# A change to a kernel

A Trainium2 kernel in Tile. Each change is traced through the code before it is run; then its result is given, and at the end why.

## The inputs

From the reference program:

~~~python
D_MODEL = 1024
BATCH = 1
SEQ = 1024
DEPTH = 1
N_META = 16
D_CONV = D_MODEL
CONV_WIDTH = 31
HG_HEADS = 8
HG_DK = 128
HG_DV = D_MODEL // HG_HEADS
D_HK = HG_HEADS * HG_DK
D_HV = HG_HEADS * HG_DV
CHUNK = 64
EPS = 1e-6
SPLIT_SIZES = (D_CONV, D_CONV, D_CONV, D_HK, D_HK, D_HV, D_HV, D_MODEL, D_MODEL)
D_IN = D_CONV * 3 + D_HK * 2 + D_HV * 2 + D_MODEL * 2
_first_inputs = first_inputs
_narrow_inputs = first_inputs
LEFT_CHUNKS = 8
BAND = (LEFT_CHUNKS + 1) * CHUNK
ATT_HEAD_DIM = 64
ATT_HEADS = D_MODEL // 128
ATT_WIDTH = ATT_HEADS * ATT_HEAD_DIM
REL_CLIP = 128
CONV_CH = D_MODEL // 4
CONV_K = 3
SG_WIDTH = D_MODEL // 4
SG_GROUPS = 4
SG_GROUP_DIM = SG_WIDTH // SG_GROUPS
SG_BLOCK = 128
GROUP_DIM = 64
MIX_WIDTH = ATT_WIDTH + CONV_CH + SG_WIDTH
N_GROUPS = MIX_WIDTH // GROUP_DIM
IN_WIDTH = 3 * ATT_WIDTH + 3 * CONV_CH + 2 * SG_WIDTH
D_FF = 4 * D_MODEL
_first_inputs_2 = second_inputs
_narrow_inputs_2 = second_inputs
D_MIX = D_MODEL
OFF_Q = 0
def setup_inputs(seed=0):
    out = dict(first_inputs(seed))
    for name, value in second_inputs(seed + 1).items():
        if name != "x":
            out[name + "_2"] = value
    for name, value in third_inputs(seed + 2).items():
        if name != "x":
            out[name + "_3"] = value
    return out
def setup_inputs(seed=0):
    import zlib
    import numpy as np
    out = dict(_drawn_inputs(seed))
    spreads = {}
    factors = {'rel_bias_2': 2.765}
    for name, (base, spread) in spreads.items():
        noise = np.random.default_rng([zlib.crc32(name.encode()), seed]).standard_normal(out[name].shape)
        drawn = base * np.exp(spread * noise) if base else spread * noise
        out[name] = __import__('jax').numpy.asarray(drawn.astype(out[name].dtype))
    for name, factor in factors.items():
        out[name] = (out[name] * factor).astype(out[name].dtype)
    return out
~~~

## The kernel

This version passes the check below. Parts that the changes do not touch are left out, as marked.

~~~python
from contextlib import ExitStack
import numpy as np
import concourse.bass as bass
from concourse import mybir
F32 = mybir.dt.float32
F32R = mybir.dt.float32r
I32 = mybir.dt.int32
AF = mybir.ActivationFunctionType
ALU = mybir.AluOpType
AX = mybir.AxisListType
PSUM = bass.MemoryType.PSUM
DRAM = bass.MemoryType.DRAM
T = 1024
NM = 16
TM = T + NM
KT = 8
OPS = ("P1", "P2", "P5", "P6", "P7", "P4", "P3")
HALF = 512
XA = NM + HALF
SLOT = 4 * (14 + TM)
WN = 8 * 264
WSPLIT = 4
WIDE = 2
ALPHA = 2.0 ** 0.25
T2 = ((0, HALF), (HALF, HALF))
NEG = -1e30
VEC_SIZES = (
# ... lines 28 to 32 left out
VECS = {}
NV = 0
# ... lines 35 to 37 left out
class Body:
    def __init__(self, ctx, tc, ins, out):
# ... lines 40 to 42 left out
        self.const = e(tc.tile_pool(name="const", bufs=1))
        self.wp = e(tc.tile_pool(name="wp", bufs=2))
        self.hs = e(tc.tile_pool(name="hs", bufs=8))
        self.dr = e(tc.tile_pool(name="dr", bufs=1, space=DRAM))
        self.psd = e(tc.tile_pool(name="psd", bufs=4, space=PSUM))
        self.pss = e(tc.tile_pool(name="pss", bufs=4, space=PSUM))
        self.wk = e(tc.tile_pool(name="wk", bufs=2))
        nc = self.nc
        c = self.const
        self.vecs = c.tile([128, NV], F32, name="vecs")
        self.ones = c.tile([128, 128], F32, name="ones")
        nc.vector.memset(self.ones, 1.0)
        self.eps6 = c.tile([128, 1], F32, name="eps6")
        nc.vector.memset(self.eps6, 1e-6)
        self.eps5 = c.tile([128, 1], F32, name="eps5")
        nc.vector.memset(self.eps5, 1e-5)
        self.one1 = c.tile([128, 1], F32, name="one1")
        nc.vector.memset(self.one1, 1.0)
    def phase(self, name, bufs=2):
        self.end_phase()
        self.ph = ExitStack()
        self.pw = self.ph.enter_context(self.tc.tile_pool(name="pw" + name, bufs=bufs))
        return self.pw
    def end_phase(self):
        if getattr(self, "ph", None) is not None:
            self.ph.close()
        self.ph = None
    def hp(self):
        return self.tc.high_priority(3000)
    def vec(self, name, j=None, n=1):
        o, k = VECS[name]
        if j is None:
            return self.vecs[:, o:o + k]
        return self.vecs[:, o + j:o + j + n]
    def slot(self, shape, dt=F32, name="slot"):
        return self.hs.tile(shape, dt, tag="slot", name=name)
    def halves(self, name, dt=F32):
        return [self.slot([128, KT, HALF], dt, name=f"{name}{j}") for j in range(2)]
    def wload(self, parts=1):
        ap = self.wq.pop(0)
        n = ap.shape[-1]
        raw = self.wp.tile([128, WN], F32, tag="wraw", name="wraw", bufs=1)[:, :n]
        for o in range(0, n, n // parts):
            self.nc.sync.dma_start(out=raw[:, o:o + n // parts], in_=ap[:, o:o + n // parts])
        return raw, *(self.wp.tile([128, WN], F32R, tag=tag, name=tag)[:, :n] for tag in ("whi", "wlo"))
    def wsplit(self, w, parts=range(WSPLIT)):
        n = w[0].shape[-1] // WSPLIT
        for o in parts:
            self.split(*(a[:, n * o:n * o + n] for a in w))
    def wnext(self, priority=400):
        if not self.wq:
            return
        with self.tc.high_priority(priority):
            w = self.wload()
            self.wsplit(w)
        self.wready.append(w[1:])
    def wget(self, ahead=True):
        if not self.wready:
            self.wnext()
        r = self.wready.pop(0)
        if ahead:
            self.wnext()
        return r
    def split(self, src, hi, lo):
        self.nc.scalar.copy(out=hi, in_=src)
        self.nc.vector.tensor_tensor(out=lo, in0=src, in1=hi.bitcast(F32), op=ALU.subtract)
    def mm3(self, ps, w, x, first, last):
        mm = self.nc.tensor.matmul
        mm(ps, w[0], x[0], start=first, stop=False)
        mm(ps, w[0], x[1], start=False, stop=False)
        mm(ps, w[1], x[0], start=False, stop=last)
    def psum_d(self):
        return self.psd.tile([128, 512], F32, tag="d", name="psd")
    def psum_s(self):
        return self.pss.tile([128, 512], F32, tag="s", name="pss")
    def dense(self, w, f, x, t0=0, n=HALF, kt=KT, ks=None):
        ps = self.psum_d()[:, :n]
        v = [a.rearrange("p (f k c) -> p f k c", k=kt, c=128) for a in w]
        ks = list(ks or range(kt))
        for k in ks:
            y = x(k) if callable(x) else [a[:, k] for a in x]
            self.mm3(ps, [a[:, f, k] for a in v], [a[:, t0:t0 + n] for a in y], k == ks[0], k == ks[-1])
        return ps
    def dense_tok(self, w, x, t0, n=128):
        nf = w[0].shape[-1] // 8
        ps = self.psum_d()[:n, :nf]
        if nf == 256:
            v = [a.rearrange("p (f k c) -> p k f c", k=KT, c=128) for a in w]
        else:
            v = [a.rearrange("p (k c) -> p k c", k=KT) for a in w]
        for k in range(KT):
            self.mm3(ps, [a[:, k, t0:t0 + n] for a in x], [a[:, k] for a in v], k == 0, k == KT - 1)
        return ps
    def colsum(self, src, lhsT=None):
        ps = self.psum_s()[:, :src.shape[-1]]
        self.nc.tensor.matmul(ps, self.ones if lhsT is None else lhsT, src, start=True, stop=True)
        return ps
    def rstd(self, dst, src, scale, eps):
        self.nc.scalar.activation(out=dst, in_=src, func=AF.Sqrt, scale=scale, bias=eps[:dst.shape[0]])
        self.nc.vector.reciprocal(out=dst, in_=dst)
        return dst
    def t(self, tag="t", n=512, dt=F32):
        return self.wk.tile([128, XA], dt, tag=tag, name=tag, bufs=1 if tag == "acc" else 2)[:, :n]
    def p(self, tag, n=TM, **kw):
        return self.pw.tile([128, n], F32, tag=tag, name=tag, **kw)
    def squares(self, c, scale=None, tag="acc"):
        V, S = self.nc.vector, self.nc.scalar
# ... lines 150 to 160 left out
    def columns(self, acc):
        n = acc.shape[-1]
        ps = self.psum_s()
        for i, t in enumerate(range(0, n, 128)):
            m = min(128, n - t)
            self.nc.tensor.matmul(ps[:m, i:i + 1], acc[:, t:t + m], self.ones[:, 0:1], start=True, stop=True)
        return ps[:, 0:i + 1]
    def row(self, col, n=None):
        n = n or 128 * col.shape[-1]
        ps = self.psum_s()[:, :n]
        for i, t in enumerate(range(0, n, 128)):
            m = min(128, n - t)
            self.nc.tensor.matmul(ps[:, t:t + m], col[:m, i:i + 1].to_broadcast([m, 128]), self.ident[:m, :m], start=True, stop=True)
        return ps
    def head_wide(self, col):
        wide = self.t("r")
        self.nc.scalar.copy(out=wide.rearrange("p (m c) -> p m c", c=64), in_=col.unsqueeze(2).to_broadcast([128, 8, 64]))
        return wide
    def head_rows(self, wide):
        ps = self.psum_s()
        for m in range(4):
            c = slice(128 * m, 128 * m + 128)
            self.nc.tensor.matmul(ps[:, c], wide[:, c], self.ident, start=True, stop=True)
        return ps
    def col(self):
        return self.wk.tile([128, 4], F32, tag="col", name="col", bufs=8)
    def split_scaled(self, src, scale, hi, lo):
        self.nc.scalar.activation(out=hi, in_=src, func=AF.Copy, scale=scale)
        self.nc.vector.scalar_tensor_tensor(out=lo, in0=src, scalar=scale, in1=hi.bitcast(F32), op0=ALU.mult, op1=ALU.subtract)
    def layernorm_T(self, c, eps, tag="t"):
        V, S = self.nc.vector, self.nc.scalar
        acc = self.t("acc")
        V.tensor_tensor(out=acc, in0=c(0), in1=c(1), op=ALU.add)
        for k in range(2, KT):
            V.tensor_tensor(out=acc, in0=acc, in1=c(k), op=ALU.add)
        mu = self.col()
        S.activation(out=mu, in_=self.columns(acc), func=AF.Copy, scale=1.0 / 1024)
        mu = self.row(mu)
        acc = self.t("acc")
        for k in range(KT):
            V.tensor_tensor(out=c(k), in0=c(k), in1=mu, op=ALU.subtract)
            sq = acc if k == 0 else self.t(tag)
            S.activation(out=sq, in_=c(k), func=AF.Square)
# ... lines 204 to 208 left out
    def split_halves(self, src, name, shape=None):
        Y = []
        for hf in range(2):
            y = [self.slot([128, KT, HALF], F32R, name=f"{name}{hf}{j}") for j in range(2)]
            for k in range(KT):
                self.split(src(hf, k), y[0][:, k], y[1][:, k])
            Y.append(y)
        return Y
    def order(self):
        i = self.i
        W = i["w_in"]
        ga, gb, gz, gq, gf, gi, gr, gmc, gmr = range(9)
        o = []
        for p in range(4):
            o += [W[g, p] for g in (gf, gq, gi, gb, ga, gmc, gmr)]
        for g in (gr, gz):
            o += [W[g, p] for p in range(4)]
# ... lines 226 to 229 left out
        W = i["w_in_2"]
# ... lines 231 to 237 left out
    def run(self):
        nc = self.nc
        self.x0 = [self.slot([128, KT, n], name="xf") for n in (XA, HALF)]
        self.ident = self.const.tile([128, 128], F32, name="ident")
        def load(hf, u):
            n = self.x0[hf].shape[-1] // 2
            for k in range(0, KT, 4):
                t = XA * hf + n * u
                nc.sync.dma_start(out=self.x0[hf][:, k:k + 4, n * u:n * u + n], in_=self.i["xT"][:, k:k + 4, t:t + n])
        with self.hp():
            o = VECS["lb0"][0]
            nc.sync.dma_start(out=self.vecs[:, o:o + 16], in_=self.i["vecs"][:, o:o + 16])
            load(0, 0)
            nc.sync.dma_start(out=self.ident, in_=self.i["ident"])
            self.lb = self.bounds()
            self.wq, self.wready = self.order(), []
            self.w0 = self.wload(2)
            self.wready.append(self.w0[1:])
        load(0, 1)
        for j in (slice(0, o), slice(o + 16, NV)):
            nc.sync.dma_start(out=self.vecs[:, j], in_=self.i["vecs"][:, j])
        load(1, 0)
        load(1, 1)
        H = self.block1()
        self.block3(*self.block2(H))
        self.end_phase()
    def out_proj(self, Y, w_name, ks, res, alpha, post, start=None, each=None):
        V = self.nc.vector
        H, kept = [], {}
        for hf in range(2):
            h = self.slot([128, KT, HALF], name=f"H{hf}")
            if start is not None:
                start(hf)
            for p in (2, 3, 1, 0) if hf else range(4):
                w = kept[p] if p in kept else self.wget(hf == 1 or p < 3)
                if hf == 0 and p > 1:
                    kept[p] = w
                for j in range(2):
                    kt = 2 * p + j
                    xr = self.t("xr")
                    with self.hp():
                        self.nc.gpsimd.dma_start(out=xr, in_=res(hf, kt))
                    ps = self.dense(w, j, Y[hf], ks=ks)
                    with self.hp():
                        if alpha is None:
                            V.tensor_tensor(out=h[:, kt], in0=ps, in1=xr, op=ALU.add)
                        else:
                            V.scalar_tensor_tensor(out=h[:, kt], in0=xr, scalar=alpha, in1=ps, op0=ALU.mult, op1=ALU.add)
                    if each is not None:
                        each(hf, kt, h[:, kt])
                if hf == 1 and p == 2:
                    self.wnext()
            if post is not None:
                post(hf, h)
            H.append(h)
        return H
    def mlp_up(self, B, H, up, late=None):
        nc = self.nc
        V, S, PE = nc.vector, nc.scalar, nc.tensor
        self.phase("m", 1)
        hd = self.dr.tile([128, 4, 7, 4, HALF], F32, name="hd")
        def quarters(tag):
            t = self.p(tag, 4 * HALF)
            return [t[:, HALF * j:HALF * j + HALF] for j in range(4)]
        def activate(dst, src=None):
            S.activation(out=dst, in_=dst if src is None else src, func=AF.Relu)
            S.activation(out=dst, in_=dst, func=AF.Square)
            return dst
        def store(p, name, src):
            nc.gpsimd.dma_start(out=hd[:, p // 4, OPS.index(name), p % 4], in_=src)
        def sums(p, b11, b12, b21, b22):
            t2, t3, t4 = quarters("v")[:3]
            V.tensor_tensor(out=t3, in0=b22, in1=b12, op=ALU.subtract)
            V.tensor_tensor(out=b12, in0=b12, in1=b11, op=ALU.subtract)
            V.tensor_tensor(out=t2, in0=b22, in1=b12, op=ALU.subtract)
            V.tensor_tensor(out=t4, in0=b21, in1=t2, op=ALU.subtract)
            for name, x in (("P7", t3), ("P5", b12), ("P6", t2), ("P4", t4)):
                store(p, name, x)
        ws = [self.wget(), self.wget(False)]
        hid = {}
        for hf in range(2):
            if hf:
                (b11, b21), (b12, b22) = ([h[:, 4 * kh:4 * kh + 4] for kh in range(2)] for h in H)
                TT = [self.slot([128, 2, 4, HALF], F32R, name=f"T{j}") for j in range(1, 3)]
                t3, t4 = (quarters(tag) for tag in "vs")
                sub = lambda o, x, y: V.tensor_tensor(out=o, in0=x, in1=y, op=ALU.subtract)
                for k in range(4):
                    sub(t3[k], b22[:, k], b12[:, k])
                    sub(b11[:, k], b12[:, k], b11[:, k])
                    self.split(b11[:, k], TT[0][:, 0, k], TT[0][:, 1, k])
                for k in range(4):
                    sub(b11[:, k], b22[:, k], b11[:, k])
                    self.split(b11[:, k], TT[1][:, 0, k], TT[1][:, 1, k])
                    sub(t4[k], b21[:, k], b11[:, k])
                if late is not None:
                    late()
                TT += [self.slot([128, 2, 4, HALF], F32R, name=f"T{j}") for j in range(3, 5)]
                for t, o in ((t3, TT[2]), (t4, TT[3])):
                    for k in range(4):
                        self.split(t[k], o[:, 0, k], o[:, 1, k])
            for p in range(2):
                for j in range(2):
                    ps = self.dense(ws[p], j, lambda k: [B[hf][k // 4][:, x, k % 4] for x in range(2)])
                    with self.hp():
                        h = hid[j, hf, p] = activate(self.t((("t", "r"), ("xr", "acc"))[hf][j]), ps)
                        if (j, hf) != (0, 1):
                            store(p, {(0, 0): "P1", (1, 0): "P2", (1, 1): "P3"}[j, hf], h)
                if hf:
                    sums(p, *(hid[j, x, p] for j in range(2) for x in range(2)))
        T1, T2, T3, T4 = TT
        (B11, B21), (B12, B22) = B
        moving = {"P1": B11, "P2": B21, "P3": B22, "P4": T4, "P5": T1, "P6": T2, "P7": T3}
        NS = 14
        seq = [(n, name) for n in range(NS) for name in OPS]
        st = [{} for _ in range(NS)]
        ring = []
        def load(n):
            if n < NS:
                raw = self.wp.tile([128, WN], F32, tag="wraw", name="wraw", bufs=1)[:, :2048]
                nc.sync.dma_start(out=raw, in_=self.i[up][2 + n])
                st[n]["A"] = {(f + 1, k + 1): raw[:, 1024 * f + 512 * k:1024 * f + 512 * k + 512] for f in range(2) for k in range(2)}
        def prepare(i):
            n, name = seq[i]
            z = st[n]
            if i % 2 == 0:
                tag = ("whi", "wlo")[i // 2 % 2]
                ring.append(self.wp.tile([128, WN], F32R, tag=tag, name=tag)[:, :2048].rearrange("p (o x c) -> p o x c", o=2, x=2))
            op = z[name] = ring[-1][:, i % 2]
            A = z["A"]
            def combine(key, x, y, o, dst=None):
                if key == "S" and dst is None:
                    z["t"] = quarters("s")
                z[key] = z["t"].pop(0) if dst is None else dst
                V.tensor_tensor(out=z[key], in0=x, in1=y, op=o)
            if name == "P5":
                combine("S", A[2, 1], A[2, 2], ALU.add)
            elif name == "P6":
                combine("S", z["S"], A[1, 1], ALU.subtract, z["S"])
            elif name == "P7":
                combine("S3", A[1, 1], A[2, 1], ALU.subtract)
            elif name == "P3":
                combine("S4", A[1, 2], z["S"], ALU.subtract)
            src = {"P1": A[1, 1], "P2": A[1, 2], "P3": z.get("S4"), "P4": A[2, 2], "P5": z.get("S"), "P6": z.get("S"),
                   "P7": z.get("S3")}[name]
            self.split(src, op[:, 0], op[:, 1])
            if name == "P3":
                load(n + 1)
        def product(i):
# ... lines 386 to 392 left out
            def add(dst, src, ps=ps):
                V.tensor_tensor(out=dst, in0=ps, in1=src, op=ALU.add)
                return dst
            with self.hp():
                if name == "P1":
                    z["P1s"] = self.t("r")
                    S.copy(out=z["P1s"], in_=ps)
                elif name == "P2":
                    z["B11"] = activate(add(self.t("t"), z["P1s"]))
                    store(n + 2, "P1", z["B11"])
                elif name == "P5":
                    z["P5s"] = ps
# ... lines 405 to 417 left out
                sums(n + 2, z["B11"], z["B12"], z["B21"], z["B22"])
        AHEAD = 6
        load(0)
        for i in range(-AHEAD, len(seq)):
            if i + AHEAD < len(seq):
                with self.tc.high_priority(200):
                    prepare(i + AHEAD)
            if i >= 0:
                product(i)
        return hd
    def mlp_down(self, hd, res, alpha, down, done, tokens=False, step=None):
        nc = self.nc
        V, S = nc.vector, nc.scalar
        H, saved = [], []
        groups = (("P1",), ("P5", "P4"), ("P6", "P7"), ("P2",), ("P3",))
        blocks = {"P1": (0,), "P5": (2, 3), "P6": (0, 2), "P2": (1,), "P3": (1,)}
        seq = [(g, name, c) for g in groups for c in range(4) for name in g]
        A, ops, banks = {}, {}, {}
        def fetch(i):
            g, name, c = seq[i]
            if name != g[0]:
                return
            t = A[g, c] = self.slot([128, 2, 4 * HALF], name="A")
            for j, x in enumerate(blocks[name]):
                nc.sync.dma_start(out=t[:, j], in_=down[c, x])
        def prepare(i):
            g, name, c = seq[i]
            raw = self.p("s" if i % 2 or not i else "v", 4 * HALF)
            nc.gpsimd.dma_start(out=raw.rearrange("p (k t) -> p k t", k=4), in_=hd[:, c, OPS.index(name)])
            x = self.slot([128, 2, 4, HALF], F32R, name="Bx")
            w = [self.wp.tile([128, WN], F32R, tag=tag, name=tag)[:, :4 * HALF] for tag in ("whi", "wlo")]
            t = A[g, c]
            if name == "P5" and c % 2 == 0:
                saved.append(self.slot([128, 2, 4 * HALF], name="S"))
            s = saved[c // 2][:, c % 2] if saved else None
            dst, a, b, o = {"P5": (s, t[:, 0], t[:, 1], ALU.add), "P6": (s, s, t[:, 0], ALU.subtract),
                            "P7": (t[:, 0], t[:, 0], t[:, 1], ALU.subtract), "P3": (t[:, 0], t[:, 0], s, ALU.subtract),
                            "P4": (t[:, 1], None, None, None)}.get(name, (t[:, 0], None, None, None))
            xs = [y.rearrange("p k t -> p (k t)") for y in (x[:, 0], x[:, 1])]
            for k in range(0, 4, WIDE):
                u = slice(HALF * k, HALF * (k + WIDE))
                if a is not None:
                    V.tensor_tensor(out=dst[:, u], in0=a[:, u], in1=b[:, u], op=o)
                self.split(dst[:, u], w[0][:, u], w[1][:, u])
                self.split(raw[:, u], *(y[:, u] for y in xs))
            ops[i] = w, x
        def add(dst, x, y):
            V.tensor_tensor(out=dst, in0=x, in1=y, op=ALU.add)
        def residual(dst, src, hf, fh, m):
            i, j = (hf, fh) if tokens else (fh, hf)
            xr = self.t("xr")
            nc.gpsimd.dma_start(out=xr, in_=res[:, 4 * i + m, HALF * j:HALF * j + HALF])
            V.scalar_tensor_tensor(out=dst, in0=xr, scalar=alpha, in1=src, op0=ALU.mult, op1=ALU.add)
        def evacuate(name, m, ps):
            c12, c11, c22, c21 = (h[:, m] for h in H)
            with self.hp():
                if name == "P1":
                    S.copy(out=c12, in_=ps)
                    residual(c11, ps, 0, 0, m)
# ... lines 477 to 487 left out
                elif name == "P3":
                    add(c12, ps, c12)
                    done(1, 0, m, c12)
            if name == "P6":
                add(c21, c21, c12)
                add(c22, c22, c12)
                S.copy(out=c12, in_=c22)
        def product(i):
            g, name, c = seq[i]
            w, x = ops.pop(i)
            if c == 0:
                banks[name] = [(self.psum_s if len(banks) % 2 else self.psum_d)() for _ in range(4)]
            if (name, c) == ("P1", 2):
                for j in range(2):
                    t = self.slot([128, 2, 4, HALF], name=f"sum{j}")
                    H.extend((t[:, 0], t[:, 1]))
            c12, c11, c22, c21 = (h[:, c] for h in H) if H else [None] * 4
            if name == "P2":
                residual(c22, c22, 1, 1, c)
                residual(c12, c12, 1, 0, c)
                done(1, 1, c, c22)
                done(0, 1, c, c21)
            elif name == "P3":
                done(0, 0, c, c11)
            if step is not None:
                step(name, c)
            for m in range(4):
                ps = banks[name][m]
# ... lines 516 to 538 left out
    def block1(self):
        nc, tc = self.nc, self.tc
        V, S = nc.vector, nc.scalar
        wk = self.phase("1", 4)
        X = []
        def scales(hf, i, tag):
            xf = self.x0[hf]
            n = xf.shape[-1] // 2
            full, rest = divmod(n, 128)
            acc, r = self.squares(xf[:, :, n * i:n * i + n], tag=tag), self.col()
            ps = self.columns(acc)
            self.rstd(r[:, :full], ps[:, :full], 1.0 / 1024, self.eps6)
            if rest:
                self.rstd(r[:rest, full:full + 1], ps[:rest, full:full + 1], 1.0 / 1024, self.eps6)
            return r
        def normed(hf, i, r):
            xf = self.x0[hf]
            n = xf.shape[-1] // 2
            u = slice(n * i, n * i + n)
            if i == 0:
                X.append([self.slot([128, KT, 2 * n], F32R, name=f"X{hf}{j}") for j in range(2)])
            row = self.row(r, n)
            for k in range(KT):
                V.scalar_tensor_tensor(out=xf[:, k, u], in0=xf[:, k, u], scalar=self.vec("norm_g", k), in1=row,
                                       op0=ALU.mult, op1=ALU.mult)
                self.split(xf[:, k, u], *(x[:, k, u] for x in X[hf]))
        ALL = ((0, 0, 0, 264), (264, 0, 264, 264), (XA, 1, 0, HALF))
        NOM = ((0, 0, NM, HALF), (HALF, 1, 0, HALF))
        lb = self.lb
        od = self.dr.tile([128, KT, T], F32, name="od")
        gates = [self.dr.tile([128, KT, T], F32, name=nm) for nm in ("mconv", "mrec")]
        CA = [self.slot([128, 4, 14 + TM], name=f"CA{j}") for j in range(2)]
        for j in range(2):
            nc.gpsimd.memset(CA[j][:, :, 0:14], 0.0)
        C = lambda hf, k: CA[k // 4][:, k % 4, HALF * hf:HALF * hf + HALF]
        for hp in range(4):
            fs, ks = [self.p("A"), self.p("A")], []
            def forget(x):
                for d, hf, t0, n in ALL:
                    for j in range(2):
                        if hf == x:
                            S.activation(out=fs[j][:, d:d + n], in_=self.dense(wf, j, X[hf], t0, n), func=AF.Sigmoid)
            def query(x):
                d, hf, t0, n = NOM[x]
                for j in range(2):
                    S.activation(out=qs[j][:, 1 + d:1 + d + n], in_=self.dense(wq, j, X[hf], t0, n), func=AF.Silu)
            if hp == 0:
# ... lines 586 to 605 left out
                masks = sa[:, 3456:3776].bitcast(I32).rearrange("p (l c) -> p l c", l=5)
                nc.sync.dma_start(out=masks, in_=self.i["masks"])
                st = [sb[:, 128 * m:128 * m + 128] for m in range(8)] + [sa[:, 3776:]]
                ob = sb[:, 0:1024]
                attn = sb[:, 1024:2048]
                nc.gpsimd.memset(attn, 0.0)
                forget(1)
                self.wnext()
# ... lines 614 to 621 left out
            for j in range(2):
# ... lines 623 to 627 left out
                V.tensor_scalar(out=k, in0=f, scalar1=-1.0, scalar2=1.0, op0=ALU.mult, op1=ALU.add)
                ks.append(k)
            wi = self.wget()
            for m in range(9):
# ... lines 632 to 656 left out
            for dr in gates:
                w = self.wget()
                for j in range(2):
                    for d, hf, t0, n in NOM:
                        g = self.t("t")
                        ps = self.dense(w, j, X[hf], t0, n)
                        with self.hp():
                            S.activation(out=g, in_=ps, func=AF.Sigmoid)
                        nc.gpsimd.dma_start(out=dr[:, 2 * hp + j, d:d + n], in_=g)
        O = self.halves("O")
        for p in range(4):
            w = self.wget()
            for j in range(2):
                kt = 2 * p + j
                for hf, (_, x, t0, n) in enumerate(NOM):
                    o = O[hf][:, kt]
                    nc.gpsimd.dma_start(out=o, in_=od[:, kt, HALF * hf:HALF * hf + HALF])
                    g = self.t("t")
                    ps = self.dense(w, j, X[x], t0, n)
# ... lines 676 to 682 left out
        zd = self.dr.tile([128, KT, T], F32, name="zd")
        for p in range(4):
            w = self.wget()
            for j in range(2):
                for d, hf, t0, n in NOM:
                    g = self.t("t")
                    ps = self.dense(w, j, X[hf], t0, n)
                    with self.hp():
                        S.activation(out=g, in_=ps, func=AF.Silu)
                    nc.gpsimd.dma_start(out=zd[:, 2 * p + j, d:d + n], in_=g)
        def convolved():
            for hf in range(2):
                for k in range(KT):
                    g = self.t("r")
                    nc.gpsimd.dma_start(out=g, in_=zd[:, k, HALF * hf:HALF * hf + HALF])
                    c = C(hf, k)
                    V.tensor_tensor(out=c, in0=c, in1=g, op=ALU.mult)
        M = None
        for src, gate in ((lambda hf, k: O[hf][:, k], gates[1]), (C, gates[0])):
            Y = self.split_halves(src, "Y")
            first = M is None
            if first:
                M = self.halves("M")
# ... lines 706 to 720 left out
        Y = self.split_halves(lambda hf, k: M[hf][:, k], "Ym")
        self.end_phase()
        gg = self.const.tile([128, 8], F32, name="gg")
        V.tensor_tensor(out=gg, in0=self.vec("final_g"), in1=self.vec("mix_g"), op=ALU.mult)
        self.x2 = self.dr.tile([128, KT, T], F32, name="x2")
        self.N = []
        H = self.out_proj(Y, "w_out", range(KT), lambda hf, kt: self.i["xT"][:, kt, NM + HALF * hf:NM + HALF * hf + HALF], None, None,
# ... lines 728 to 745 left out
    def bounds(self):
        V, S = self.nc.vector, self.nc.scalar
        lb = self.const.tile([128, 4, 8], F32, name="lb")
        V.tensor_tensor(out=lb[:, 0], in0=self.vec("lb0"), in1=self.vec("lb1"), op=ALU.max)
        for j in range(2):
            V.tensor_tensor(out=lb[:, 1 + j], in0=self.vec(f"lb{j}"), in1=lb[:, 0], op=ALU.subtract)
            S.activation(out=lb[:, 1 + j], in_=lb[:, 1 + j], func=AF.Exp)
        V.tensor_tensor(out=lb[:, 2], in0=lb[:, 1], in1=lb[:, 2], op=ALU.add)
        V.reciprocal(out=lb[:, 2], in_=lb[:, 2])
        V.tensor_tensor(out=lb[:, 0], in0=lb[:, 1], in1=lb[:, 2], op=ALU.mult)
        V.tensor_scalar(out=lb[:, 3], in0=lb[:, 0], scalar1=-1.0, scalar2=1.0, op0=ALU.mult, op1=ALU.add)
        return lb
    def hgrn_head(self, h, f, k, q, v, attn, masks, kT, st, ob, od):
        nc = self.nc
        V, S, PE = nc.vector, nc.scalar, nc.tensor
        unit = lambda m: slice(NM + 128 * m, NM + 128 * m + 128)
        G, g0 = f, NM
        for lv in range(7):
            L = 1 << lv
# ... lines 765 to 827 left out
    def block2(self, _):
        nc, tc = self.nc, self.tc
        V, S, PE = nc.vector, nc.scalar, nc.tensor
        N = self.N
        wk = self.phase("2", 2)
# ... lines 833 to 835 left out
        tril = wk.tile([128, 128], F32, name="tril", bufs=1)
        nc.sync.dma_start(out=tril, in_=self.i["tri"])
        V.tensor_tensor(out=sgw, in0=sgw, in1=tril.unsqueeze(1).to_broadcast([128, 4, 128]), op=ALU.mult)
# ... lines 839 to 848 left out
        blk = wk.tile([128, 2], F32, name="blk", bufs=1)
# ... lines 850 to 854 left out
        def project(i):
            w = self.wget()
            for hf in range(2):
                for j in range(2):
                    ps = self.dense(w, j, N[hf])
                    hi, lo = (qk[i % 2][:, j, x, HALF * hf:HALF * hf + HALF] for x in range(2))
                    a = self.t("t")
                    V.scalar_tensor_tensor(out=a, in0=ps, scalar=0.125 if j == 0 else 1.0, in1=rb[hf], op0=ALU.mult, op1=ALU.mult)
                    self.split(a, hi, lo)
                    yield
# ... lines 865 to 960 left out
        bs = wk.tile([128, 8, 6], F32, name="bs", bufs=1)
        mv = wk.tile([128, 8, 2], F32, name="mv", bufs=1)
# ... lines 963 to 976 left out
        gr = wk.tile([128, 8, 4], F32, name="gr", bufs=1)
# ... lines 978 to 1012 left out
        Z = []
# ... lines 1014 to 1045 left out
        res = self.dr.tile([128, KT, T], F32, name="res")
        B = []
        def post(hf, h):
            r = self.row(self.rstd(self.col(), self.columns(self.squares(h)), 1.0 / 1024, self.eps6))
            B.append([self.slot([128, 2, 4, HALF], F32R, name=f"B{hf}{j}") for j in range(2)])
            for k in range(KT):
                V.scalar_tensor_tensor(out=h[:, k], in0=h[:, k], scalar=self.vec("mlp_g", k), in1=r, op0=ALU.mult, op1=ALU.mult)
                b = B[hf][k // 4]
                self.split(h[:, k], b[:, 0, k % 4], b[:, 1, k % 4])
        Hn = self.out_proj(Z, "w_out_2", (0, 1, 2, 3, 6, 7, 4, 5), lambda hf, kt: self.x2[:, kt, HALF * hf:HALF * hf + HALF], None, post,
                          each=lambda hf, kt, h: nc.gpsimd.dma_start(out=res[:, kt, HALF * hf:HALF * hf + HALF], in_=h))
        self.x3 = self.dr.tile([128, KT, T], F32, name="x3")
        g = self.vec("fin2_g")
        squares, tiles = {}, []
        def operand(hf, kt, h):
            if len(self.N) == hf:
                self.N.append([self.slot([128, KT, HALF], F32R, name=f"N{hf}{j}") for j in range(2)])
            self.split_scaled(h, g[:, kt:kt + 1], self.N[hf][0][:, kt], self.N[hf][1][:, kt])
        def done(hf, fh, m, h):
            first = hf not in squares
            if first:
                squares[hf] = self.t("r" if hf else "acc")
            sq = squares[hf] if first else self.t("t")
            S.activation(out=sq, in_=h, func=AF.Square)
            if not first:
                V.tensor_tensor(out=squares[hf], in0=squares[hf], in1=sq, op=ALU.add)
            if (hf, fh) == (1, 0):
                operand(hf, m, h)
            else:
                tiles.append((hf, 4 * fh + m, h))
        def step(name, c):
            if name == "P3" and c > 1:
                for x in [x for x in tiles if c == 3 or x[0] == 0]:
                    operand(*x)
                    tiles.remove(x)
        H = self.mlp_down(self.mlp_up(B, Hn, "w_up_2"), res, 1.0, self.i["w_down_2"], done, step=step)
        self.rc, self.rb = [], []
        def scale(hf):
            r = self.rstd(self.col(), self.columns(squares[hf]), 1.0 / 1024, self.eps6)
            rb = self.t("r")
            S.copy(out=rb, in_=self.row(r))
            self.rc.append(r)
            self.rb.append(rb)
        def store(hf):
            for k in range(KT):
                h = H[hf][k // 4][:, k % 4]
                V.scalar_tensor_tensor(out=h, in0=h, scalar=g[:, k:k + 1], in1=self.rb[hf], op0=ALU.mult, op1=ALU.mult)
            for k in range(0, KT, 4):
                nc.gpsimd.dma_start(out=self.x3[:, k:k + 4, HALF * hf:HALF * hf + HALF], in_=H[hf][k // 4])
        return scale, store
    def block3(self, scale, store):
        nc, tc = self.nc, self.tc
        V, S, PE = nc.vector, nc.scalar, nc.tensor
        X, rb, rc = self.N, self.rb, self.rc
        wk = self.phase("3", 2)
        one = lambda name, shape: wk.tile(shape, F32, name=name, bufs=1)
# ... lines 1102 to 1104 left out
        bg = one("bg", [128, 8])
        nc.sync.dma_start(out=bg, in_=self.i["b_gate"])
        ws = [self.wget(), self.wget()]
        for hf in range(2):
# ... lines 1109 to 1124 left out
        tri = one("tri", [128, 128])
        nc.sync.dma_start(out=tri, in_=self.i["tri"])
        neg = one("neg", [128, 128])
        nc.sync.dma_start(out=neg, in_=self.i["neg"])
        c3 = lambda ap: ap.rearrange("p (c h) -> p c h", h=4)
        lf, l2 = one("lf", [128, 32]), one("l2", [128, 32])
        V.tensor_scalar(out=c3(lf), in0=gt[:, :, 4:8], scalar1=-1.0, scalar2=None, op0=ALU.mult)
        V.tensor_tensor(out=c3(l2), in0=gt[:, :, 4:8], in1=c3(lf), op=ALU.min)
        S.activation(out=l2, in_=l2, func=AF.Exp)
        S.activation(out=l2, in_=l2, func=AF.Ln, bias=self.one1)
        V.tensor_scalar_min(out=c3(lf), in0=gt[:, :, 4:8], scalar1=0.0)
        V.tensor_tensor(out=lf, in0=lf, in1=l2, op=ALU.subtract)
        ps = self.psum_s()
        PE.matmul(ps[:, :32], tri, lf, start=True, stop=True)
        a, b = one("a", [128, 32]), one("b", [128, 32])
        S.copy(out=a, in_=ps[:, :32])
        V.tensor_tensor(out=c3(b), in0=gt[:, :, 0:4], in1=c3(a), op=ALU.subtract)
        rows = one("rows", [32, 2, 128])
        ps = self.psum_s()
# ... lines 1144 to 1147 left out
        V.tensor_tensor_scan(out=cm, data0=rows[:, 0], data1=rows[:, 0], initial=-3.0e38, op0=ALU.max, op1=ALU.max)
# ... lines 1149 to 1153 left out
        V.tensor_tensor(out=r1[:, 1], in0=r1[:, 0], in1=r1[:, 1], op=ALU.add)
# ... lines 1155 to 1158 left out
        V.tensor_copy(out=r1[:, 3, 4:32], in_=r1[:, 2, 0:28])
        V.tensor_tensor(out=r1[:, 4], in0=r1[:, 0], in1=r1[:, 3], op=ALU.add)
        V.tensor_tensor(out=r1[:, 4], in0=r1[:, 4], in1=r1[:, 2], op=ALU.subtract)
        S.activation(out=r1[:, 4], in_=r1[:, 4], func=AF.Exp)
        V.tensor_tensor(out=r1[:, 5], in0=r1[:, 0], in1=r1[:, 2], op=ALU.subtract)
        ps = self.psum_s()
        PE.matmul(ps[:, :96], self.ones[0:1, :], r1[:, 3:6].rearrange("p j t -> p (j t)"), start=True, stop=True)
        bc = one("bc", [128, 3, 32])
        S.copy(out=bc, in_=ps[:, :96].rearrange("p (j t) -> p j t", j=3))
# ... lines 1168 to 1170 left out
        V.tensor_tensor(out=mx, in0=ps[:, 0:32], in1=bc[:, 0], op=ALU.max)
        V.tensor_tensor(out=si, in0=bc[:, 0], in1=mx, op=ALU.subtract)
        S.activation(out=si, in_=si, func=AF.Exp)
        V.tensor_tensor(out=em, in0=a, in1=mx, op=ALU.add)
        S.activation(out=em, in_=em, func=AF.Exp, scale=-1.0)
        V.tensor_tensor(out=we, in0=b, in1=bc[:, 2], op=ALU.add)
# ... lines 1177 to 1179 left out
        R = one("R", [32, 128])
# ... lines 1181 to 1183 left out
        for h in range(4):
# ... lines 1185 to 1206 left out
            for b4 in range(2):
# ... lines 1208 to 1211 left out
                for i in range(4):
# ... lines 1213 to 1215 left out
                    col = 4 * c + h
                    PE.matmul(pr[:, o], self.ident[:32, col:col + 1].to_broadcast([32, 128]), R, start=True, stop=True)
                    V.scalar_tensor_tensor(out=d[:, o], in0=pr[:, o], scalar=b[:, col:col + 1], in1=neg, op0=ALU.add, op1=ALU.min)
                    PE.matmul(pq[:, o], k[:, tk], q[:, tk], start=True, stop=True)
                    if c < 7:
                        PE.transpose(pk[:, o], k[:, tk], self.ident)
# ... lines 1222 to 1224 left out
            for g in ((0, 1, 2), (3, 4, 5), (6, 7)):
# ... lines 1226 to 1228 left out
                for i, c in enumerate(g):
                    tk = slice(128 * c, 128 * c + 128)
                    col = 4 * c + h
                    PE.matmul(pn[:, i], pt[:, tk], v1[:, c, h], start=True, stop=True)
                    if c:
                        PE.matmul(pi[:, i], q[:, tk], cs[:, c % 2], start=True, stop=True)
                        S.activation(out=it[:, i], in_=pi[:, i], func=AF.Copy, scale=si[:, col:col + 1])
                    if c < 7:
                        pc = self.psum_s()[:, :129]
                        PE.matmul(pc, kw[:, c], v1[:, c, h], start=True, stop=True)
                        if c:
                            V.scalar_tensor_tensor(out=cs[:, (c + 1) % 2], in0=cs[:, c % 2], scalar=bc[:, 1, col:col + 1], in1=pc,
# ... lines 1241 to 1259 left out
            for c in range(8):
                V.tensor_scalar(out=hh[:, c, h], in0=nd[:, c, 0:128], scalar1=mv[:, c, 0:1], scalar2=mv[:, c, 1:2],
                                op0=ALU.subtract, op1=ALU.mult)
        wpl = one("wpl", [128, 4, 128])
        nc.sync.dma_start(out=wpl, in_=self.i["w_pool"])
        inv = one("inv", [128, 4, 16])
        nc.sync.dma_start(out=inv, in_=self.i["invcnt"])
        yp = self.slot([128, 4, T], name="yp")
        for p in range(2):
            w = self.wget()
            for j in range(2):
# ... lines 1271 to 1281 left out
                d = s1[:, 1 + (g + 1) % 2, 16:]
                V.scalar_tensor_tensor(out=d, in0=src[:, 16:], scalar=1.0 / win, in1=s1[:, 0, 16:], op0=ALU.mult, op1=ALU.subtract)
                V.tensor_tensor(out=src[:, 16:32], in0=src[:, 16:32], in1=inv[:, g], op=ALU.mult)
                V.tensor_tensor(out=d[:, 0:16], in0=src[:, 16:32], in1=s1[:, 0, 16:32], op=ALU.subtract)
                for hf in range(2):
                    ps = self.psum_s()
                    PE.matmul(ps, wpl[:, g], d[:, HALF * hf:HALF * hf + HALF], start=True, stop=True)
                    S.activation(out=yp[:, g, HALF * hf:HALF * hf + HALF], in_=ps, func=AF.Copy, scale=self.vec("pool_s", g))
        Z = []
        for p in range(2):
            w = self.wget()
            for hf in range(2):
# ... lines 1294 to 1301 left out
                    V.scalar_tensor_tensor(out=o, in0=ps, scalar=self.vec("hn_g", h), in1=o, op0=ALU.mult, op1=ALU.mult)
                if p:
                    Z.append([self.slot([128, KT, HALF], F32R, name=f"Zm{hf}{j}") for j in range(2)])
                    for k in (4, 5, 6, 7, 0, 1, 2, 3):
                        self.split((og if k < 4 else yp)[:, k % 4, HALF * hf:HALF * hf + HALF], *(z[:, k] for z in Z[hf]))
        self.end_phase()
        B = []
        res = self.dr.tile([128, 8, 1024], F32, name="res")
        def post(hf, h):
            self.layernorm_T(lambda k: h[:, k], self.eps5)
            B.append([self.slot([128, 2, 4, HALF], F32R, name=f"B{hf}{j}") for j in range(2)])
            for k in range(KT):
                S.activation(out=h[:, k], in_=h[:, k], func=AF.Identity, scale=self.vec("ln1_g", k), bias=self.vec("ln1_b", k))
                b = B[hf][k // 4]
                self.split(h[:, k], b[:, 0, k % 4], b[:, 1, k % 4])
        H = self.out_proj(Z, "w_out_3", (4, 5, 6, 7, 0, 1, 2, 3), lambda hf, kt: self.x3[:, kt, HALF * hf:HALF * hf + HALF], ALPHA, post)
        def turn(hf):
            for m in range(4):
                for fh in range(2):
                    ps = self.psum_s()
                    for k in range(4):
                        PE.transpose(ps[:, 128 * k:128 * k + 128], H[hf][:, 4 * fh + k, 128 * m:128 * m + 128], self.ident)
                    t = self.t("acc" if m % 3 == 2 else "xr")
                    (V.tensor_copy if hf and fh else S.copy)(out=t, in_=ps)
                    nc.gpsimd.dma_start(out=res[:, 4 * hf + m, HALF * fh:HALF * fh + HALF], in_=t)
        turn(0)
        hd = self.mlp_up(B, H, "w_ff1_3", lambda: turn(1))
        gb = self.wp.tile([128, WN], F32, tag="wraw", name="ln2", bufs=1)[:, :2048].rearrange("p (j c) -> p j c", j=2)
        nc.sync.dma_start(out=gb, in_=self.i["ln2"])
        bs, mv = self.p("bs", 8 * 12, bufs=1).rearrange("p (c h s) -> p c h s", c=8, h=2), self.p("mv", 8 * 3, bufs=1).rearrange("p (c s) -> p c s", c=8)
        tiles = {}
        def done(hf, fh, m, y):
            c = 4 * hf + m
            V.bn_stats(out=bs[:, c, fh], in_=y)
            if c not in tiles:
                tiles[c] = fh, y
                return
            mu, r, s = (mv[:, c, j:j + 1] for j in range(3))
            V.bn_aggr(out=mv[:, c, 0:2], in_=bs[:, c])
            o, x = tiles[c]
            u, w = slice(HALF * fh, HALF * fh + HALF), slice(HALF * o, HALF * o + HALF)
            V.scalar_tensor_tensor(out=y, in0=y, scalar=mu, in1=gb[:, 0, u], op0=ALU.subtract, op1=ALU.mult)
            self.rstd(r, r, 1.0, self.eps5)
            V.tensor_scalar(out=s, in0=mu, scalar1=r, scalar2=-1.0, op0=ALU.mult, op1=ALU.mult)
            S.activation(out=x, in_=x, func=AF.Identity, scale=r, bias=s)
            nc.gpsimd.tensor_tensor(out=x, in0=x, in1=gb[:, 0, w], op=ALU.mult)
            V.scalar_tensor_tensor(out=y, in0=y, scalar=r, in1=gb[:, 1, u], op0=ALU.mult, op1=ALU.add)
            (V if c == 7 else nc.gpsimd).tensor_tensor(out=x, in0=x, in1=gb[:, 1, w], op=ALU.add)
            nc.sync.dma_start(out=self.out[:, c, u], in_=y)
            nc.sync.dma_start(out=self.out[:, c, w], in_=x)
        self.mlp_down(hd, res, ALPHA, self.i["w_ff2_3"], done, True)
def pairs(w, nf=2):
    k, n = w.shape
    kt = 16 // nf
    return np.ascontiguousarray(
        w.reshape(k // (128 * kt), kt, 128, n // (128 * nf), nf, 128).transpose(0, 3, 2, 4, 1, 5).reshape(-1, 128, 2048))
def cols(v):
    return v.reshape(-1, 128).T
def layout(d):
    a = {}
    xm = np.concatenate([d["meta_tokens"], d["x"][0]], axis=0)
    a["xT"] = np.ascontiguousarray(xm.T.reshape(8, 128, TM).transpose(1, 0, 2))
    a["w_in"] = pairs(d["w_in"][0]).reshape(9, 4, 128, 2048)
    for n in ("w_conv_out", "w_rec_out", "w_out", "w_out_2", "w_up_2", "w_out_3", "w_ff1_3"):
        a[n] = pairs(d[n][0])
    for n in ("w_down_2", "w_ff2_3"):
        a[n] = np.ascontiguousarray(d[n][0].reshape(4, 4, 2, 128, 2, 512).transpose(0, 4, 2, 3, 1, 5).reshape(4, 4, 128, 2048))
    w = d["w_in_2"][0]
    il = lambda q, k: np.concatenate([q.reshape(1024, 4, 1, 128), k.reshape(1024, 4, 1, 128)], axis=2).reshape(1024, 1024)
    a["w_in_2"] = pairs(np.concatenate([il(w[:, 0:512], w[:, 512:1024]), w[:, 1024:]], axis=1))
    w = d["w_in_3"][0]
    a["wv0_3"] = np.ascontiguousarray(
        np.concatenate([w[:, 1024:1280], w[:, 1536:1544]], axis=1).reshape(8, 128, 264).transpose(1, 0, 2).reshape(128, WN))
    a["w_in_3"] = pairs(np.concatenate([w[:, 1280:1536], il(w[:, 0:512], w[:, 512:1024]), w[:, 1544:]], axis=1))
    rel = np.arange(128)[:, None] + 512 - np.arange(640)[None, :]
    i, j = np.arange(128)[:, None], np.arange(640)[None, :]
    ok = (j // 64 >= i // 64) & (j // 64 <= i // 64 + 8)
    a["bias"] = np.where(ok[None], d["rel_bias_2"][0][:, np.clip(rel, -128, 128) + 128], np.float32(NEG)).astype(np.float32)
    a["sg_w"] = np.ascontiguousarray(d["sg_w_2"][0].transpose(2, 0, 1))
    a["sg_ln"] = np.ascontiguousarray(np.broadcast_to(np.stack([d["sg_ln_g_2"][0], d["sg_ln_b_2"][0]])[None], (128, 2, 256)))
    a["ln2"] = np.ascontiguousarray(np.broadcast_to(np.stack([d["ln2_g_3"][0], d["ln2_b_3"][0]])[None], (128, 2, 1024)))
    a["b_gate"] = np.ascontiguousarray(np.broadcast_to(d["b_gate_3"], (128, 8)))
    a["w_pool"] = np.ascontiguousarray(d["w_pool_3"][0].transpose(1, 0, 2))
# ... lines 1385 to 1406 left out
    for lv in range(5):
        L = 1 << lv
        ms.append((s // (2 * L) == c // L) & (s % (2 * L) < L))
    a["masks"] = np.ascontiguousarray(np.stack(ms, axis=1)).astype(np.int32)
    win = np.array([2, 4, 8, 16])[:, None]
# ... lines 1412 to 1414 left out
def kernel(**inputs):
# ... lines 1416 to 1420 left out
    aps = {n[3:-5]: nc.dram_tensor(n, v.shape, mybir.dt.from_np(v.dtype), kind="ExternalInput").ap() for n, v in arrays.items()}
    out = nc.dram_tensor("out_0_dram", (128, 8, 1024), F32, kind="ExternalOutput").ap()
# ... lines 1423 to 1429 left out
~~~

## The check

Each version is built for the chip and then run in the instruction-level simulator with its race detector on. The run must end, and the outputs must be finite and agree with the reference within bounds. A version can fail by a data race, a semaphore race, a deadlock, NaN or inf, wrong values, a read of memory that it has not written, or a refusal by the build. The simulator fills memory that was never written with NaN and refuses most reads of bytes that still belong to an earlier tile. Tile gives a tile its slot at its first write; tiles of one tag take their slots in the order in which the code first writes them, while other ready work may be reordered; a deadlock over slots is found when the kernel is built.

## Change 1, to the kernel above

~~~diff
--- before.py
+++ after.py
@@ -78,10 +78,12 @@
         return self.hs.tile(shape, dt, tag="slot", name=name)
     def halves(self, name, dt=F32):
         return [self.slot([128, KT, HALF], dt, name=f"{name}{j}") for j in range(2)]
+    def wraw(self):
+        return self.wp.tile([128, WN], F32, tag="wraw", name="wraw", bufs=1)
     def wload(self, parts=1):
         ap = self.wq.pop(0)
         n = ap.shape[-1]
-        raw = self.wp.tile([128, WN], F32, tag="wraw", name="wraw", bufs=1)[:, :n]
+        raw = self.wraw()[:, :n]
         for o in range(0, n, n // parts):
             self.nc.sync.dma_start(out=raw[:, o:o + n // parts], in_=ap[:, o:o + n // parts])
         return raw, *(self.wp.tile([128, WN], F32R, tag=tag, name=tag)[:, :n] for tag in ("whi", "wlo"))
@@ -353,7 +355,7 @@
         ring = []
         def load(n):
             if n < NS:
-                raw = self.wp.tile([128, WN], F32, tag="wraw", name="wraw", bufs=1)[:, :2048]
+                raw = self.wraw()[:, :2048]
                 nc.sync.dma_start(out=raw, in_=self.i[up][2 + n])
                 st[n]["A"] = {(f + 1, k + 1): raw[:, 1024 * f + 512 * k:1024 * f + 512 * k + 512] for f in range(2) for k in range(2)}
         def prepare(i):
@@ -442,7 +444,7 @@
                 nc.sync.dma_start(out=t[:, j], in_=down[c, x])
         def prepare(i):
             g, name, c = seq[i]
-            raw = self.p("s" if i % 2 or not i else "v", 4 * HALF)
+            raw = self.p("s" if i % 2 or not i else "v", 4 * HALF) if i != 1 else self.wraw()[:, :4 * HALF]
             nc.gpsimd.dma_start(out=raw.rearrange("p (k t) -> p k t", k=4), in_=hd[:, c, OPS.index(name)])
             x = self.slot([128, 2, 4, HALF], F32R, name="Bx")
             w = [self.wp.tile([128, WN], F32R, tag=tag, name=tag)[:, :4 * HALF] for tag in ("whi", "wlo")]
@@ -1326,7 +1328,7 @@
                     nc.gpsimd.dma_start(out=res[:, 4 * hf + m, HALF * fh:HALF * fh + HALF], in_=t)
         turn(0)
         hd = self.mlp_up(B, H, "w_ff1_3", lambda: turn(1))
-        gb = self.wp.tile([128, WN], F32, tag="wraw", name="ln2", bufs=1)[:, :2048].rearrange("p (j c) -> p j c", j=2)
+        gb = self.wraw()[:, :2048].rearrange("p (j c) -> p j c", j=2)
         nc.sync.dma_start(out=gb, in_=self.i["ln2"])
         bs, mv = self.p("bs", 8 * 12, bufs=1).rearrange("p (c h s) -> p c h s", c=8, h=2), self.p("mv", 8 * 3, bufs=1).rearrange("p (c s) -> p c s", c=8)
         tiles = {}
~~~

### Trace

1. The hunks, in order.
 - New method `wraw()` returns a `[128, WN]` F32 tile of pool `wp`, tag `wraw`, `bufs=1`. `wload` takes its staging tile through it.
 - `load(n)` in `mlp_up` takes its staging tile through it.
 - `prepare(i)` in `mlp_down`: for `i == 1`, `raw` comes from tag `wraw` instead of phase tag `v`.
 - `gb` in `block3` comes through `wraw()`; its name changes from `ln2` to `wraw`.

2. `wraw()` and `wload`. Tag, shape, dtype, pool and `bufs=1` are those of the old line, and the slice `[:, :n]` is the same. No attribute named `wraw` is assigned in the printed lines. Nothing moves here.

3. `load(n)`. The slice is `[:, :2048]` out of 2112, as before. The trips are `load(0)`, then `load(n + 1)` after each P3, with `load(13)` the last and `load(14)` skipped by `if n < NS`. Each tile waits for the splits and combines that read its predecessor's `A`. Closed by the unchanged arguments.

4. `prepare(1)`, shape and operands. `raw` is `[128, 2048]` F32, filled by `nc.gpsimd.dma_start(out=raw.rearrange(...), in_=hd[:, c, OPS.index(name)])`. `seq[1]` is `(("P1",), "P1", 1)`, so the source is `hd[:, 1, 0]`, four blocks of 512, and 4*512 = 2048 matches. The readers are `self.split(raw[:, u], ...)` for k = 0 and 2: a ScalarE copy and a VectorE subtract over SBUF. All of it is written by that DMA first, so no unwritten bytes are read. The operands are legal.

5. `prepare` tags. i = 0 takes `s`, i = 1 now `wraw`, i = 2 `v`, i = 3 `s`. Before, i = 1 took `s` (`i % 2` is 1), not `v` as step 1 said. That is the correction: the tag replaced is `s`. The new tile lets the second load avoid waiting for the first one's splits. Phase `m` has `bufs=1`, so the saving is plausible.

6. Who holds the single `wraw` slot when `prepare(1)` first writes, in `block2`? The previous owner is the tile of `load(13)` of `mlp_up(B, Hn, "w_up_2")`. Its readers are the combines and splits of n = 13, none of which needs anything from `mlp_down`. `mlp_up` begins with `ws = [self.wget(), self.wget(False)]`, and the second does not fetch ahead. The next printed owner is a `wget` in `block3`, after. This call closes: the slot frees when the n = 13 operands are prepared.

7. The same question in `block3`. The order in the code is `hd = self.mlp_up(...)`, then `gb = self.wraw()...`, then `nc.sync.dma_start(out=gb, in_=self.i["ln2"])`, then `self.mlp_down(hd, res, ALPHA, self.i["w_ff2_3"], done, True)`. So `gb` is first written before any `prepare`, and tiles of one tag take slots in that order. With one slot, `raw` of `prepare(1)` must wait until `gb` is released.

8. When is `gb` released? After its last accessor. The accessors are in `done`: `in1=gb[:, 0, u]`, `in1=gb[:, 0, w]`, `in1=gb[:, 1, u]`, `in1=gb[:, 1, w]`, run at the second visit to each token tile c. The last printed visits are the P3 ones, `done(1, 0, m, c12)`.

9. Do those reads need `raw` of i = 1? `ops[1] = w, x` holds its splits, popped by `product(1)`, which supplies chunk c = 1 of the P1 banks (four made at c == 0). `evacuate` for P1 does `S.copy(out=c12, in_=ps)` and `residual(c11, ps, 0, 0, m)`. c12 then feeds `add(c21, c21, c12)` and `add(c22, c22, c12)`, and `add(c12, ps, c12)` before the last `done`. The matmul lines of `product` are left out, but c = 1 is one quarter of the contraction and its operands exist only in `ops[1]`. Every y and x that `done` multiplies with `gb` therefore descends from that raw tile.

10. The cycle: the DMA into `raw(1)` waits for the release of `gb`; the release waits for the `done` reads; those wait for the P1 results; those wait for the splits of `raw(1)`. Reordering ready work cannot break it, since none of these is ready.

11. `gb` itself: the old line already used tag `wraw`, `bufs=1`, and had no later `wraw` owner in the printed code. The name change alone does nothing; the new owner after it makes the conflict.

12. Weighing: races and unwritten reads did not appear, and space is unchanged because no tag is added. The cycle on slot `wraw` in the second `mlp_down` is certain on every schedule and would be met while slots are assigned at build, before any value is computed. The forecast is a deadlock.

Verdict before the run: it deadlocks (chance of passing: 3 in 100).

### Result

The version deadlocked.

~~~text
DeadlockException: Deadlock detected!
Tile wraw_24238 (needed by I-24239, InstDMACopy from kernel.py::448) is waiting for a slot of tag 'wraw' (without tag= or offset=, a tile's tag is its name) of pool 'wp' (bufs=1); all of that tag's slots are held by wraw_24215.
Tile s_24515 (needed by I-24516, InstDMACopy from kernel.py::448) is waiting for a slot of tag 's' (without tag= or offset=, a tile's tag is its name) of pool 'pwm' (bufs=1); all of that tag's slots are held by s_24369.
Tile xr_24496 (needed by I-24497, InstDMACopy from kernel.py::471) is waiting for a slot of tag 'xr' (without tag= or offset=, a tile's tag is its name) of pool 'wk' (bufs=2); all of that tag's slots are held by xr_24464, xr_24480.
Tile v_24432 (needed by I-24433, InstDMACopy from kernel.py::448) is waiting for a slot of tag 'v' (without tag= or offset=, a tile's tag is its name) of pool 'pwm' (bufs=1); all of that tag's slots are held by v_24305.
If the tiles on a line above must be live at the same time, raise bufs= for their tag or give some of them another tag.
  line 1425, in kernel: with _tile.TileContext(nc) as tc:
~~~

## Trying a fix

Steps 7 to 10 found it: `wraw_24238`, the i = 1 load by I-24239 at line 448, waits for the slot held by `wraw_24215`, which is `gb`. The s, v and xr waits follow. The repair must first write `gb` after that load, as no `gb` read precedes `done`.

~~~diff
--- before.py
+++ after.py
@@ -1329,9 +1329,12 @@
         turn(0)
         hd = self.mlp_up(B, H, "w_ff1_3", lambda: turn(1))
-        gb = self.wraw()[:, :2048].rearrange("p (j c) -> p j c", j=2)
-        nc.sync.dma_start(out=gb, in_=self.i["ln2"])
+        gb = None
         bs, mv = self.p("bs", 8 * 12, bufs=1).rearrange("p (c h s) -> p c h s", c=8, h=2), self.p("mv", 8 * 3, bufs=1).rearrange("p (c s) -> p c s", c=8)
         tiles = {}
         def done(hf, fh, m, y):
+            nonlocal gb
+            if gb is None:
+                gb = self.wraw()[:, :2048].rearrange("p (j c) -> p j c", j=2)
+                nc.sync.dma_start(out=gb, in_=self.i["ln2"])
             c = 4 * hf + m
             V.bn_stats(out=bs[:, c, fh], in_=y)
~~~

The first `done` needs P1 sums, so the code writes `raw` of i = 1 first. That tile is free after its splits, which need nothing from `gb`; then `gb` takes the slot and keeps it, with no later owner in the printed code. One load is issued, and no tag or byte is added. The remaining risk is the left-out product order, or a second fault in the simulated run that the build stop hid; both look small. Chance of passing: 90 in 100.

The patched version passed the check.

The run confirms that moving the first write of `gb` into `done` ends the wait, and that the `block2` call was sound as it stood; it is a pass in the simulator, not a run on a chip. The patch cures the fault and keeps all of the change. It gives up the early `ln2` load, which now stands at the first `done`. That `done` comes after `prepare(1)` rests partly on left-out lines. No other printed place needs mending. The "must" before the patch is too strong: a later first write of `gb` is one repair, and putting i = 1 back on tag `s` would also end the wait, at the price of the change.

## Why change 1 failed

The deciding rule is the check's own: tiles of one tag are first written in code order, and a tile of a `bufs=1` tag gets its slot only once the earlier owner has had its last use. An earlier owner whose last use needs the later tile can never be released.

Before the change, `gb` was the last printed owner of tag `wraw`, and the load of `prepare(1)` took tag `s`, so nothing queued behind `gb`.

On a chip. The build stops while the instructions are being ordered, so no program exists and nothing reaches a chip.

The trace in hindsight. The forecast was right, by the right cause. Steps 7 to 10 decided it. Step 1 is false where it says "instead of phase tag `v`". With `"s" if i % 2 or not i else "v"`, i = 1 gives `s`; step 5 corrects it. Recounted and holding: `seq[1]` is P1 with c = 1, the source is `hd[:, 1, 0]`, 4 * 512 = 2048, and `load(13)` is the last load. Steps 8 and 9 rest partly on left-out lines of `evacuate` and `product`; the message bears out the blocked slot. The message does not name the block, but the patched version leaves the `block2` call as it was and passes, so step 6 holds and the holder was `gb`.

To carry over. When a tile is moved to a `bufs=1` tag, list that tag's other owners in code order and check whether an earlier one is released only by work that needs the new tile.
